# A change to a kernel

A Trainium2 kernel in raw Bass. Each change is traced through the code before it is run; then its result is given, and at the end why.

## The inputs

From the reference program:

~~~python
D_MODEL = 1024
BATCH = 1
SEQ = 256
DEPTH = 2
MEM_TOKENS = 256
GRID_W = 64
A_HEADS = 4
A_HEAD_DIM = D_MODEL // 8
A_WIDTH = A_HEADS * A_HEAD_DIM
A_CONV = 5
A_CHUNK = 128
B_HEADS = 8
B_HEAD_DIM = D_MODEL // 16
B_WIDTH = B_HEADS * B_HEAD_DIM
NA_ROWS = 8
NA_COLS = 16
C_HEADS = 8
C_HEAD_DIM = D_MODEL // 16
C_WIDTH = C_HEADS * 2 * C_HEAD_DIM
Q_BLOCK = 128
X_HEADS = 4
X_HEAD_DIM = D_MODEL // X_HEADS
FFN_HIDDEN = -(-8 * D_MODEL // (3 * 256)) * 256
ROPE_THETA = 10000.0
LN_EPS = 1e-5
DEEPNORM_ALPHA = (2 * DEPTH) ** 0.25
DEEPNORM_BETA = (8 * DEPTH) ** -0.25
N_EVEN = (DEPTH + 1) // 2
N_ODD = DEPTH // 2
EVEN_IN = 4 * A_WIDTH + 4 * A_HEADS + 3 * B_WIDTH
STATE_NEG = -1e30
MEM_LEN = 256
BLOCK_Q = 128
H_A = 8
DH_A = 64
DC_A = 128
H_IDX = 8
DH_IDX = 64
TOPK_MAX = 256
H_SB = 8
DH_SB = 64
C_CONV = 512
CONV_W = 3
W_A = H_A * DH_A
W_SB = H_SB * DH_SB
W_BRANCH = 512
N_BRANCH = 3
H_X = 4
DH_X = 128
D_FF = 2816
N_BUCKETS = 32
MAX_DISTANCE = 128
N_LN = 4
def setup_inputs(seed=0):
    out = dict(first_inputs(seed))
    for name, value in second_inputs(seed + 1).items():
        if name != "x":
            out[name + "_2"] = value
    return out
def setup_inputs(seed=0):
    import zlib
    import numpy as np
    out = dict(_drawn_inputs(seed))
    spreads = {}
    factors = {'even_rpb': 8.0,
     'odd_lambda': 6.864,
     'odd_subln_g': 7.336,
     'b_gate_2': 8.0,
     'kv_norm_g_2': 8.0,
     'rel_bias_2': 8.0}
    for name, (base, spread) in spreads.items():
        noise = np.random.default_rng([zlib.crc32(name.encode()), seed]).standard_normal(out[name].shape)
        drawn = base * np.exp(spread * noise) if base else spread * noise
        out[name] = __import__('jax').numpy.asarray(drawn.astype(out[name].dtype))
    for name, factor in factors.items():
        out[name] = (out[name] * factor).astype(out[name].dtype)
    return out
~~~

## The kernel

This version passes the check below. Parts that the changes do not touch are left out, as marked.

~~~python
from contextlib import ExitStack
import numpy as np
import concourse.bass as bass
from concourse import mybir
F32 = mybir.dt.float32
F32R = mybir.dt.float32r
ALU = mybir.AluOpType
ACT = mybir.ActivationFunctionType
AX = mybir.AxisListType.X
P = 128
D = 1024
KC = D // P
S = 256
TB = S // P
TILE = 2048
RAW, PARTS = 3, 3
FFN = 2816
HC = FFN // P
PAIRS = (HC - 4) // 2
BESIDE = 3
WARM = 8
WARM_X = 9
HEAD = 3
ALPHA = 4.0 ** 0.25
EPS = 1e-5
NEG = -1e30
LAM_INIT = 0.8 - 0.6 * float(np.exp(-0.3))
TOPK = 64
FOUND = -3e38
BUCKETS = 32
W3 = 3 * P
ROWS = {"even_conv_w": 0, "b_gate_2": 40, "conv_w_2": 88, "kv_norm_g_2": 112, "odd_subln_g": 114}
N_ROWS = 115
CONST = {}
CONST_W = 0
for _name, _w in (("ident", 128), ("tri_le", 128), ("tri_ge", 128), ("causal_le", 128),
                  ("causal_ge", 128), ("na_rows", 128), ("cos", 512), ("sin", 512), ("topk_causal", 384),
                  ("strict", 384), ("strict_neg", 384), ("bucket", 512)):
    CONST[_name] = (CONST_W, _w)
    CONST_W += _w
def shape_constants():
    c = {}
    i = np.arange(P)
    c["ident"] = np.eye(P)
    c["tri_le"] = (i[:, None] <= i[None, :])
    c["tri_ge"] = (i[:, None] >= i[None, :])
    qc = (i % 64)[:, None]
    kc = qc + i[None, :] - 63
    start = np.clip(qc - 8, 0, 48)
    c["na_rows"] = np.where((kc >= start) & (kc < start + 16), 0.0, NEG)
    c["causal_le"] = np.where(i[None, :] <= i[:, None], 0.0, NEG)
    c["causal_ge"] = np.where(i[None, :] >= i[:, None], 0.0, NEG)
    inv = np.float32(10000.0) ** (-np.arange(0, 64, 2, dtype=np.float32) / np.float32(64))
    ang = np.arange(S, dtype=np.float32)[None, :] * inv.astype(np.float32)[:, None]
    for name, table in (("cos", np.cos(ang)), ("sin", np.sin(ang))):
        c[name] = np.tile(np.concatenate([0.125 * table, table], axis=1), (4, 1))
    c["sin"] = c["sin"] * np.where(i % 64 < 32, -1.0, 1.0)[:, None]
    seen = np.where(i[None, :] <= i[:, None], 0.0, NEG)
    c["topk_causal"] = np.concatenate([seen, np.zeros((P, P)), seen], axis=1)
    later = (i[:, None] < i[None, :])
    c["strict"] = np.concatenate([later, np.ones((P, P)), later], axis=1)
    c["strict_neg"] = np.where(c["strict"], 0.0, NEG)
    n = np.maximum(255 - np.arange(512), 0)
    nf = np.maximum(n, 1).astype(np.float32)
    large = 16 + (np.log(nf / np.float32(16)) / np.float32(np.log(8.0)) * 16).astype(np.int32)
    bucket = np.where(n < 16, n, np.minimum(large, BUCKETS - 1))
    onehot = np.zeros((P, 512))
    onehot[bucket, np.arange(512)] = 1.0
    c["bucket"] = onehot
    return np.concatenate([np.asarray(c[k], np.float32) for k in CONST], axis=1)
def program(nc, ctx, A, out, LAST=14):
    def sb(name, shape, dt=F32, on=None):
        return (on or ctx).enter_context(nc.sbuf_tensor(name, shape, dt))
    def sem(name):
        return ctx.enter_context(nc.semaphore(name))
    x = sb("x", [P, TB, D])
    z = sb("z", [P, TB, D])
    sb("gap_xh", [P, 112])
    st = ExitStack()
    mem_x = sb("mem_x", [P, TB, D], F32, st)
    st.close()
    xh = sb("xh", [P, KC, S], F32R)
    xl = sb("xl", [P, KC, S], F32R)
    sb("gap_oh", [P, 16])
    st = ExitStack()
    btab = sb("btab", [8, 512], F32, st)
    st.close()
    st = ExitStack()
    gs = sb("gs", [P, 8, 512], F32, st)
    st.close()
    oh = sb("oh", [P, KC, S], F32R)
    ol = sb("ol", [P, KC, S], F32R)
    raw = sb("raw", [P, RAW, TILE])
    wh = sb("wh", [P, PARTS, TILE], F32R)
    wl = sb("wl", [P, PARTS, TILE], F32R)
# ... lines 96 to 101 stand in the diff
    st.close()
    st = ExitStack()
    rv = sb("rv", [64, 8, 7, 31], F32, st)
    st.close()
    prob = sb("prob", [P, 2, 512])
    probT = sb("probT", [P, 2, 512])
# ... lines 108 to 127 stand in the diff
    xq = sb("xq", [P, KC, S], F32, st)
    xk = sb("xk", [P, KC, S], F32, st)
# ... lines 130 to 140 stand in the diff
    ec = sb("ec", [P, 640], F32, st)
    sb("gap_ec", [P, 128], F32, st)
    qkT = sb("qkT", [P, KC, S], F32, st)
    cpad = sb("cpad", [P, KC, S + 4], F32, st)
    av = sb("av", [P, TB, 4, 130], F32, st)
    ao = sb("ao", [P, 4, S], F32, st)
    bq = sb("bq", [P, 4, S], F32, st)
    bk = sb("bk", [P, 4, S], F32, st)
    bv = sb("bv", [P, TB, 512], F32, st)
    pk = sb("pk", [P, 2, 4, P], F32, st)
    cn = sb("cn", [P, 2, 4, 130], F32, st)
    gt = sb("gt", [P, 2, 16], F32, st)
    gT = sb("gT", [16, S], F32, st)
    gbias = sb("gbias", [P, 16], F32, st)
    lf = sb("lf", [P, 4, TB, 8], F32, st)
    bs = sb("bs", [P, 32], F32, st)
    cc_ = sb("cc_", [P, TB, 8], F32, st)
    mm_ = sb("mm_", [P, 10, 2, 2, 4], F32, st)
    prow = sb("prow", [P, P], F32, st)
    boneh = sb("boneh", [P, 512], F32, st)
    brel0 = sb("brel0", [BUCKETS, 8], F32, st)
    rpad = sb("rpad", [64, 2, 7, P], F32, st)
    st.close()
    st = ExitStack()
    pad_a = sb("pad_a", [P, 768 + KC * S], F32, st)
    cm = sb("cm", [P, 2, 2, 4, P], F32, st)
    st.close()
    st = ExitStack()
    oc = sb("oc", [P, 1024], F32, st)
    rq = sb("rq", [P, 16, S], F32, st)
    rt = sb("rt", [P, 3, 512], F32, st)
    rs = sb("rs", [P, 2, 512], F32, st)
    rx = sb("rx", [P, 2, 512], F32, st)
    dv = sb("dv", [P, TB, D], F32, st)
    lamt = sb("lamt", [P, 4, 64], F32, st)
    lam = sb("lam", [P, 8], F32, st)
    on = sb("on", [P, 8, TB, P], F32, st)
    osq = sb("osq", [P, 8, TB, P], F32, st)
    oss = sb("oss", [P, 4, 8 * TB], F32, st)
    st.close()
    st = ExitStack()
    sc_ = sb("sc_", [P, 3 * W3], F32, st)
    sb("gap_sc", [P, 1536 - 3 * W3], F32, st)
    tge = sb("tge", [P, P], F32, st)
    qaT = sb("qaT", [P, 4, S], F32, st)
    iqT = sb("iqT", [P, 4, S], F32, st)
    ikT = sb("ikT", [P, S], F32, st)
    ckn = sb("ckn", [P, TB, P], F32, st)
    ckT = sb("ckT", [P, S], F32, st)
    iw = sb("iw", [P, TB, 8], F32, st)
    uk = sb("uk", [P, 4, P], F32, st)
    uv = sb("uv", [P, 8, 64], F32, st)
    ql = sb("ql", [P, 2, S], F32, st)
    vs = sb("vs", [P, TB, 512], F32, st)
    top8 = sb("top8", [P, 8], F32, st)
    selm = sb("selm", [P, TB, S], F32, st)
    zc = sb("zc", [P, 2, S + 2], F32, st)
    gth = sb("gth", [P, 2, 384], F32, st)
    olat = sb("olat", [P, 2, S], F32, st)
    yh = sb("yh", [P, 12, S], F32R, st)
    yl = sb("yl", [P, 12, S], F32R, st)
    cks = sb("cks", [P, 4], F32, st)
    ones_r = sb("ones_r", [P, P], F32R, st)
    st.close()
    st = ExitStack()
    sb("gap_sx", [P, 3 * W3], F32, st)
    sp_l1 = sb("sp_l1", [P, W3], F32R, st)
    sb("gap_sy", [P, P + 4 * S], F32, st)
    sp_h = sb("sp_h", [P, 2, W3], F32R, st)
    sp_l0 = sb("sp_l0", [P, W3], F32R, st)
    tge_r = sb("tge_r", [P, P], F32R, st)
    st.close()
    def bias_of(g):
        return cm[:, :, :, :, :].rearrange("p d t h l -> p (d t) (h l)")[:, g - 2, :] if 2 <= g < 6 else bm[:, g % 2, :]
    score = bm[:, 0, :].rearrange("p (t s) -> p t s", t=TB)
    keys_of = (slice(0, P), slice(P, W3))
    cksq = bm[:, 1, 0:2 * P].rearrange("p (t c) -> p t c", t=TB)
    qsT = z[:, 0, :].rearrange("p (c s) -> p c s", c=4)
    ksT = z[:, 1, :].rearrange("p (c s) -> p c s", c=4)
    smT = z[:, :, :].rearrange("p a (b h l) -> p a b h l", b=2, h=4)
# ... lines 221 to 250 left out
        for kind, which in (("ffn", 0), ("merge", 0), ("cross", 0), ("ffn", 1)):
# ... lines 252 to 263 left out
        kind, blk, layer, which = SUB[j]
# ... lines 265 to 1113 left out
    def _(act):
# ... lines 1115 to 1130 left out
                act.activation(part_of(t, 0)[:, half:], raw_tile(t)[:, half:], ACT.Copy).then_inc(sig("w_high"), 1)
# ... lines 1132 to 1163 left out
        def norm(j):
            for t in range(TB):
# ... lines 1166 to 1173 left out
                act.activation(mv[:, t, 2:3], mv[:, t, 1:2], ACT.Sqrt).then_inc(sig("std_ready"), 1)
# ... lines 1175 to 1190 left out
        def exps(g, src, dst, k0=0):
            for tb in range(TB):
                ins = act.activation(dst[:, tb * S:tb * S + S], src[:, tb * S:tb * S + S], ACT.Exp,
                                     bias=nmax[:, g % 2, k0 + tb:k0 + tb + 1],
                                     accum_out=psum_e[:, g % 2, k0 + tb:k0 + tb + 1])
# ... lines 1196 to 1200 left out
        def softmax(n_units, biased, after, beside=None):
# ... lines 1202 to 1209 left out
                        split_to(ring_tile(where[("S", g)][2] + PARTS - 1))
# ... lines 1211 to 1224 left out
        def single_cross(j):
            act.activation(psum_e[:, 0, 3:4], mv[:, 0, 2:3], ACT.Exp, scale=0.0)
# ... lines 1227 to 1235 left out
                free(("S", g), exps(g, src, (prob, logit)[u // 2][:, u % 2, :]))
# ... lines 1237 to 1442 left out
                    free(("S", g, c), exps(g, src, (prob, logit)[t % 2][:, c, :], k0=2 * c))
# ... lines 1444 to 1503 left out
        def merge(j):
# ... lines 1505 to 1566 left out
            for t in range(-1, 8 + 4):
# ... lines 1568 to 1575 left out
                if 0 <= t < 8:
# ... lines 1577 to 1579 left out
                    for tb in range(TB):
                        ins = act.activation(prob[:, g % 2, keys_of[tb]], logit[:, g % 2, keys_of[tb]], ACT.Exp,
                                             bias=nmax[:, g % 2, tb:tb + 1], accum_out=psum_e[:, g % 2, tb:tb + 1])
# ... lines 1583 to 1607 left out
    def _(dve):
# ... lines 1609 to 1673 left out
        def out_proj(j):
            _, _, c = norm_of(j)
            single = SUB[j][:2] == ("cross", 2)
            def residual(t, half):
# ... lines 1678 to 1684 left out
                link(dve.bn_stats(stat[:, t, half, :], z[:, t, f]))
# ... lines 1686 to 1700 left out
            for t in range(TB):
# ... lines 1702 to 1708 left out
                link(dve.bn_aggr(mv[:, t, 0:2], stat[:, t, 0:2, :]))
                dve.tensor_scalar(mv[:, t, 1:2], mv[:, t, 1:2], EPS / c ** 2, None, ALU.add)\
# ... lines 1711 to 1715 left out
                for half in range(2):
                    f = slice(half * 512, half * 512 + 512)
                    link(dve.scalar_tensor_tensor(z[:, t, f], z[:, t, f], mv[:, t, 0:1], gb[:, 0, f],
                                                  ALU.subtract, ALU.mult))
                    if half == 0:
                        wait("std_ready", 2 * j + t + 1)
                        link(dve.reciprocal(mv[:, t, 3:4], mv[:, t, 2:3]))
                    dve.scalar_tensor_tensor(x[:, t, f], z[:, t, f], mv[:, t, 3:4], gb[:, 1, f],
# ... lines 1724 to 1757 left out
        def neg_max(g, biased):
# ... lines 1759 to 1763 left out
                free(("S", g), dve.tensor_tensor(logit[:, g % 2, :], o[:, :], bias_of(g), ALU.add))
                await_read(("S", g))
                o = logit[:, g % 2, :]
            dve.tensor_reduce(nmax[:, g % 2, 0:2], two(o[:, :] if not biased else o), AX, ALU.max, negate=True)\
               .then_inc(sig("neg_max"), 1)
        def normalise(g, biased):
# ... lines 1770 to 1774 left out
            link(dve.reciprocal(rden[:, g % 2, 0:2], psum_e[:, g % 2, 0:2]))
            dve.tensor_tensor(two(prob[:, g % 2, :]), two(prob[:, g % 2, :]), along(rden[:, g % 2, 0:2], S),
                              ALU.mult).then_inc(sig("prob_ready"), 1)
        def single_cross(j):
            def normalise_unit(u):
# ... lines 1780 to 1782 left out
                link(dve.reciprocal(rden[:, g % 2, 0:2], psum_e[:, g % 2, 0:2]))
                dve.tensor_tensor(two(p), two(p), along(rden[:, g % 2, 0:2], S), ALU.mult)\
# ... lines 1785 to 1810 left out
            split_to(ring_tile(where[("S", base)][2] + PARTS - 1))
# ... lines 1812 to 1997 left out
        def odd(j):
# ... lines 1999 to 2043 left out
            def maxima(t):
                g = unit[0] + t
                for c in range(2):
                    o = get(("S", g, c), None if t == 1 or t >= 6 else PARTS - 1)
                    ins = dve.tensor_reduce(nmax[:, g % 2, 2 * c:2 * c + 2], two(o[:, :]), AX, ALU.max, negate=True)
                ins.then_inc(sig("neg_max"), 1)
            for t in range(8 + 1):
                if t < 6 and t != 1:
                    maxima(t)
                if 1 <= t <= 8:
# ... lines 2054 to 2057 left out
                    link(dve.reciprocal(rden[:, g % 2, 2:4], psum_e[:, g % 2, 2:4]))
                    link(dve.scalar_tensor_tensor(rden[:, g % 2, 2:4], rden[:, g % 2, 2:4], lam[:, 5:6],
                                                  psum_e[:, g % 2, 0:2], ALU.mult, ALU.mult))
                    for tb in range(TB):
                        sl = slice(tb * S, tb * S + S)
                        ins = dve.scalar_tensor_tensor(buf[:, 0, sl], buf[:, 1, sl], rden[:, g % 2, 2 + tb:3 + tb],
# ... lines 2064 to 2066 left out
                    dve.scalar_tensor_tensor(oss[:, 3, own], psum_e[:, g % 2, 0:2], EPS, psum_e[:, g % 2, 0:2],
# ... lines 2068 to 2117 left out
        def merge(j):
# ... lines 2119 to 2206 left out
            for t in range(-1, 8 + 4):
                if 1 <= t <= 8:
# ... lines 2209 to 2211 left out
                    link(dve.reciprocal(rden[:, g % 2, 0:2], psum_e[:, g % 2, 0:2]))
                    for tb in range(TB):
                        ins = dve.tensor_scalar(prob[:, g % 2, keys_of[tb]], prob[:, g % 2, keys_of[tb]],
                                                rden[:, g % 2, tb:tb + 1], None, ALU.mult)
                    ins.then_inc(sig("prob_ready"), 1)
                if 0 <= t < 8:
# ... lines 2218 to 2223 left out
                    free(("S", g), dve.tensor_tensor(logit[:, g % 2, 0:W3], o[:, 0:W3], bm[:, g % 2, 0:W3], ALU.add))
                    await_read(("S", g))
                    for tb in range(TB):
                        ins = dve.tensor_reduce(nmax[:, g % 2, tb:tb + 1], logit[:, g % 2, keys_of[tb]], AX, ALU.max,
# ... lines 2228 to 2471 left out
~~~

## The check

Each version is built for the chip and then run in the instruction-level simulator with its race detector on. The run must end, and the outputs must be finite and agree with the reference within bounds. A version can fail by a data race, a semaphore race, a deadlock, NaN or inf, wrong values, a read of memory that it has not written, or a refusal by the build. The simulator fills memory that was never written with NaN and refuses most reads of bytes that still belong to an earlier tile. The race detector takes semaphore waits and drains, with what follows from them, as order. Queue order serves between TensorE's matmuls and transposes, except in the row-tile case below; on another engine it does not order a compute instruction's write after an earlier compute instruction's read, whatever the distance. It also counts as data races, when nothing orders them, two engines on one PSUM bank and 32-partition quadrant, reads included; two matmuls from different row tiles of one tiling mode into one bank and quadrant; and two Pool instructions in which different Q7 cores both read or both write the same 16 partitions, the cores being counted from each operand's start partition. A wait on an engine's compute instruction covers its earlier compute instructions. Most reads of SBUF or PSUM bytes last written under another tensor's name are refused, padding included.

## Change 1, to the kernel above

~~~diff
--- before.py
+++ after.py
@@ -96,6 +96,12 @@
     gb = sb("gb", [P, 2, D])
     ident = sb("ident", [P, P])
     ones = sb("ones", [P, P])
+    stat = sb("stat", [P, TB, 4, 6])
+    mv = sb("mv", [P, TB, 4])
+    nmax = sb("nmax", [P, 2, 4])
+    psum_e = sb("psum_e", [P, 2, 4])
+    rden = sb("rden", [P, 2, 4])
+    sb("gap_front", [P, 16])
     st = ExitStack()
     front_h = sb("front_h", [P, TILE], F32R, st)
     front_l = sb("front_l", [P, TILE], F32R, st)
@@ -108,20 +114,15 @@
     logit = sb("logit", [P, 2, 512])
     bm = sb("bm", [P, 2, 512])
     pc = sb("pc", [P, P])
-    stat = sb("stat", [P, TB, 4, 6])
-    mv = sb("mv", [P, TB, 4])
-    nmax = sb("nmax", [P, 2, 4])
-    psum_e = sb("psum_e", [P, 2, 4])
-    rden = sb("rden", [P, 2, 4])
     st = ExitStack()
-    sb("gap_hh", [P, 48], F32, st)
+    sb("gap_hh", [P, 32], F32, st)
     hh = sb("hh", [P, HC, S], F32R, st)
     hl = sb("hl", [P, HC, S], F32R, st)
     gate_s = sb("gate_s", [P, 2, 512], F32, st)
     hid = sb("hid", [P, 2, 512], F32, st)
     st.close()
     st = ExitStack()
-    sb("gap_mh", [P, 32], F32, st)
+    sb("gap_mh", [P, 16], F32, st)
     mh = sb("mh", [P, KC, S], F32R, st)
     ml = sb("ml", [P, KC, S], F32R, st)
     mem_n = sb("mem_n", [P, TB, D], F32, st)
@@ -130,11 +131,10 @@
     xv = sb("xv", [P, TB, D], F32, st)
     st.close()
     st = ExitStack()
-    sb("gap_em", [P, 32], F32, st)
     em_h = sb("em_h", [P, TILE], F32R, st)
     em_l = sb("em_l", [P, TILE], F32R, st)
     en_h = sb("en_h", [P, TILE], F32R, st)
-    sb("gap_en", [P, 3 * 2048 + 1040], F32, st)
+    sb("gap_en", [P, 3 * 2048 + 1152], F32, st)
     en_l = sb("en_l", [P, TILE], F32R, st)
     st.close()
     st = ExitStack()
~~~

### Trace

1. The hunks in order.
   - Hunk 1: `stat` (2·4·6 = 48 words per partition), `mv` (8), `nmax` (8), `psum_e` (8), `rden` (8) and a 16-word `gap_front` are allocated after `ones`, ahead of `front_h`.
   - Hunk 2: the same five are removed after `pc`; `gap_hh` goes 48 → 32 and `gap_mh` 32 → 16.
   - Hunk 3: `gap_em` (32) goes; `gap_en` grows from 7184 to 7296 words.
   - No instruction, semaphore, PSUM bank or shape changes.

2. Absolute positions, in 4-byte words. Up to and including `ones`: seven 2048-word tensors (x, z, xh, xl, oh, ol, gb) = 14336, gaps 112 + 16, the three rings 18432, ident and ones 256, giving 33152. Before, `front_h` starts there; after, at 33152 + 96 = 33248. `prob`, `probT`, `logit`, `bm`, `pc` take 4224. The overlay base was 33152 + 4224 + 80 = 37456 and becomes 37472, so it moves 16.

3. Does the front overlay meet the moved statistics? `front_h` and `front_l` span 4096 words from 33248; `stat` to `rden` occupy 33152 to 33232. They are disjoint. Front's end stays inside `bm`, at the same offset from `prob`, and `rv` (1736 words) starts at the same point too. Nothing new is covered.

4. Could a statistic now be read under another name? All five use the outer `ctx`, and their new range is shared with no stack tensor. The writers remain, among them `bn_stats(stat...)`, `bn_aggr(mv...)`, the `nmax` reductions and `accum_out=psum_e...`. Names and instruction order are untouched, so the first writes remain the first writes.

5. FFN and cross overlays. `hh` was 37456 + 48 = 37504, now 37472 + 32 = 37504. `mh` was 37456 + 32 = 37488, now 37472 + 16 = 37488. Everything behind them stays put, while the ec, pad_a, oc, sc_ and gap_sx overlays all shift together by 16.

6. The em/en group moves differently. In offsets from the new base: em_h [0,2048), em_l [2048,4096), en_h [4096,6144), en_l [13440,15488). From the old base: [32,2080), [2080,4128), [4128,6176), [13360,15408). Formerly em_h, em_l and en_h sat exactly on mh, ml and mem_n. Now mh is [16,2064), ml [2064,4112), mem_n [4112,6160), so em_l takes mh's last 16 words and en_h takes ml's last 16. Is xq hit? It starts at 6160, past en_h's 6144. Whether the waits before em_l also cover mh's readers lies in omitted lines; mh and ml are the high and low parts of one operand.

7. FFN chunks of 256. hh starts at 32: chunk 7 is [1824,2080) and crosses the em_h/em_l boundary, as it did before ([1840,2096) around 2080). Chunk 15 is [3872,4128) around 4096, previously [3888,4144) around 4128. en_h ends in hl chunk 1 [5920,6176), as before. hid ends at 13344, below en_l's 13440; formerly it touched 13360 exactly. No new FFN chunk is met.

8. Merge. yl starts at 12444 (before any small alignment): en_l's start falls in chunk 3 under both layouts and its end in chunk 11. em_l formerly reached into ckn block 1 and now stops at its start, 4096, where en_h begins. Does en_l reach cks at 15516? Its end is 15488, so no.

9. Odd and even. rq chunk 4 is [2048,2304); em_l already met it. en_h starts at rq chunk 12. In osq, en_l starts at word 376 of 2048, against 296: block 2 both times. en_l formerly ended at 15408, already past oss's end at 15176. In even, its start stays in rpad [13320,15112). em_h now includes the first 32 words of ec, oc or sc_, tensors that it already overlapped.

10. Space. The merge overlay is the longest: 15516 + 4 + 128 = 15648. 37472 + 15648 = 53120 words = 212480 bytes, against about 212,800. The old total was 212416. About 300 bytes remain, and rounding the few odd-sized tensors (zc, cks) costs a few dozen. It fits on the printed allocations.

11. Weighing. The change is a relocation whose gaps compensate. The riskiest new access is a write of em_l or en_h over the last 16 words of mh or ml; no printed line shows such a write ahead of their readers, though its closing wait is omitted. The unchanged chunk overlaps in FFN, and the block overlaps kept or reduced in merge, point to waits that still cover it. The forecast is a pass, with a data race in that strip as the residual risk.

Verdict before the run: it passes the check (chance of passing: 85 in 100).

### Result

The version failed with a data race.

~~~text
RaceCondition: Single-core race (core 0)
WRITE(en_h) without proper synchronization with prior op READ(ml) which is PE instruction #9176, but this WRITE is only synchronized with PE instructions through #9165.
Prior Instruction I-10548 :  PE Matmult out=[dt.float32@bank2_set:[[512, 128], [1, 512]]] in=[dt.float32r@wh_set+3584:[[6144, 128], [1, 512]], dt.float32r@ml_set+1920:[[2048, 128], [1, 128]]] start_tensor_calc=False stop_tensor_calc=False tile_size=(128, 128) tile_position=(0, 0) 
Current Instruction I-19378 : ACT Activation wait:S[weights_used]>=200 out=[dt.float32r@en_h_set:[[2048, 128], [1, 2048]]] in=[dt.float32@raw_set:[[6144, 128], [1, 2048]], 0, 1, 0] func=ActivationFunctionType.Copy  update:S[w_high]++1
~~~

## Trying a fix

Step 6 found this overlap: `en_h` at [4096,6144) takes the last 16 words of `ml` at [2064,4112). PE #9176 reads `ml_set+1920`, 128 words, which include them; the ACT copy into `en_h` is ordered only through #9165. Removing `gap_em` caused it; 16 words restore the match.

~~~diff
--- before.py
+++ after.py
@@ -132,8 +132,9 @@
     st.close()
     st = ExitStack()
+    sb("gap_em", [P, 16], F32, st)
     em_h = sb("em_h", [P, TILE], F32R, st)
     em_l = sb("em_l", [P, TILE], F32R, st)
     en_h = sb("en_h", [P, TILE], F32R, st)
-    sb("gap_en", [P, 3 * 2048 + 1152], F32, st)
+    sb("gap_en", [P, 3 * 2048 + 1136], F32, st)
     en_l = sb("en_l", [P, TILE], F32R, st)
     st.close()
~~~

`em_h`, `em_l` and `en_h` again coincide with `mh`, `ml` and `mem_n`, and `en_h` ends at 6160, where `xq` starts. The smaller `gap_en` keeps `en_l` at 13440, so the space total is unchanged. Against the even, odd and merge overlays the three move 16 words; `en_h` now meets four words of `cpad` chunk 4. Waits in omitted lines likely cover that, as they likely cover `en_l`'s new place, which is the remaining risk. Chance of passing: 87 in 100.

The patched version passed the check.

By the positions both strips are gone; the run reports no race and shows that the total fits. It was not run on a chip. The patch cures the fault by placement and adds no wait. It gives up the full removal of `gap_em`. Separating `em_l` from `mh` was not tested alone. That waits cover the `cpad` overlap and `en_l`'s place was a guess at omitted lines.

## Why change 1 failed

The rule is that a write by one engine must be ordered after another engine's earlier reads of the same bytes. The check fails a version that breaks it as a data race, and takes waits and drains, with what follows from them, as order. In the original kernel both leading gaps were 32 words, so `en_h` began exactly where `ml` ended, and placement protected the early write.

The Trainium skill's architecture page calls unsynchronised access to the same memory by two engines a real hazard: on a chip the late matmul could read weight data as `ml`. Whether timing would hit it is not run.

The trace in hindsight. Step 6 had the cause in hand: "en_h takes ml's last 16". The error is in step 11, which set it aside because "no printed line shows such a write ahead of their readers". That took the absence of a printed write as order, and step 6's remark that `mh` and `ml` are two parts of one operand gives no order for `en_h`, which had touched neither before.

The printed gaps were evidence enough to doubt it. The change turned an exact border into a 16-word overlap with no wait added. The two strips also differ: `em_l` lay exactly over `ml` in the original, so its write had to follow the `ml` readers. Of these three cross tensors, `en_h` had met only `mem_n`, whose readers likely finish earlier.

Step 6's other strip, `em_l` over the end of `mh`, was not named by the message. The patched version removes it too, so its run does not show whether that strip was ordered. The positions given in step 6 hold on recount. Step 9 left out one new overlap in the even overlay: `en_h` from 4096 met the last 20 words of `cpad` chunk 4, [3856,4116), which its old start at 4128 had missed. The message does not name that pair.

To carry over. When overlaid SBUF tensors move against each other, list each pair that newly shares bytes, and treat it as unordered until waits or drains, or what follows from them, are found that put the later write after the earlier tensor's last access to those bytes.
